# A change to a kernel

A Trainium2 kernel in raw Bass. Each change is traced through the code before it is run; then its result is given, and at the end why.

## The inputs

From the reference program:

~~~python
D_MODEL = 1024
BATCH = 1
SEQ = 512
DEPTH = 2
DEC_BATCH = 8
DEC_SEQ = 8
PAST_LEN = 4096
PAGE_SIZE = 128
N_EVEN = (DEPTH + 1) // 2
N_ODD = DEPTH // 2
HALF = D_MODEL // 2
MLSTM_HEADS = 4
MLSTM_HD = HALF // MLSTM_HEADS
RWKV_HD = 64
RWKV_HEADS = HALF // RWKV_HD
RWKV_W_LORA = 64
RWKV_A_LORA = 64
RWKV_G_LORA = 128
GLA_HEADS = 4
GLA_DK = HALF // 2 // GLA_HEADS
GLA_DV = HALF // GLA_HEADS
GLA_QK = GLA_HEADS * GLA_DK
GLA_GATE_RANK = 16
GLA_TAU = 16.0
S5_CH = HALF
S5_GROUP = 16
S5_GROUPS = S5_CH // S5_GROUP
S5_P = 64
D_FF = ((8 * D_MODEL // 3 + 255) // 256) * 256
CONV_W = 3
CHUNK = 64
EPS = 1e-6
RWKV_LN_EPS = 64e-5
M_INIT = -1e30
MLSTM_COLS = 4 * HALF + 2 * MLSTM_HEADS
RWKV_COLS = 3 * HALF + RWKV_W_LORA + RWKV_A_LORA + RWKV_G_LORA
EVEN_COLS = MLSTM_COLS + RWKV_COLS
GLA_COLS = 2 * GLA_QK + 2 * HALF + GLA_GATE_RANK
ODD_COLS = GLA_COLS + S5_CH
kernel_name = 'hybrid_mlstm_rwkv7_gla_s5_step'
~~~

The reference program's inputs, by name, type and shape:

~~~text
x_prompt: float32 [1, 512, 1024]
x_sample: float32 [8, 8, 1024]
state_mlstm_C: float32 [1, 8, 4, 128, 128]
state_mlstm_n: float32 [1, 8, 4, 128]
state_mlstm_m: float32 [1, 8, 4]
state_rwkv_S: float32 [1, 8, 8, 64, 64]
state_rwkv_shift: float32 [1, 8, 1792]
state_gla_S: float32 [1, 8, 4, 64, 128]
state_s5_re: float32 [1, 8, 32, 64]
state_s5_im: float32 [1, 8, 32, 64]
state_ffn_conv: float32 [2, 8, 2, 5632]
norm_mix: float32 [2, 1024]
norm_ffn: float32 [2, 1024]
norm_final: float32 [1024]
e_w_in: float32 [1, 1024, 3848]
e_b_if: float32 [1, 8]
e_mu: float32 [1, 1792]
e_w0: float32 [1, 512]
e_w_up: float32 [1, 64, 512]
e_a0: float32 [1, 512]
e_a_up: float32 [1, 64, 512]
e_g_up: float32 [1, 128, 512]
e_k_k: float32 [1, 512]
e_k_a: float32 [1, 512]
e_r_k: float32 [1, 512]
e_ln_m_g: float32 [1, 512]
e_ln_r_g: float32 [1, 512]
e_ln_r_b: float32 [1, 512]
e_w_out: float32 [1, 1024, 1024]
o_w_in: float32 [1, 1024, 2064]
o_a_up: float32 [1, 16, 256]
o_a_b: float32 [1, 256]
o_ln_g: float32 [1, 512]
o_lam_re: float32 [1, 32, 64]
o_lam_im: float32 [1, 32, 64]
o_log_step: float32 [1, 32]
o_b_re: float32 [1, 32, 64, 16]
o_b_im: float32 [1, 32, 64, 16]
o_c_re: float32 [1, 32, 16, 64]
o_c_im: float32 [1, 32, 16, 64]
o_d: float32 [1, 512]
o_w_glu: float32 [1, 512, 512]
o_w_out: float32 [1, 1024, 1024]
f_w_up: float32 [2, 1024, 5632]
f_conv_w: float32 [2, 3, 5632]
f_conv_b: float32 [2, 5632]
f_w_down: float32 [2, 2816, 1024]
~~~

## The kernel

This version passes the check below. Parts that the changes do not touch are left out, as marked.

~~~python
from contextlib import ExitStack
import numpy as np
import concourse.bass as bass
from concourse import mybir
from concourse.alu_op_type import AluOpType as ALU
F32 = mybir.dt.float32
ACT = mybir.ActivationFunctionType
AX = mybir.AxisListType
P = 128
D_MODEL, SEQ, DEC_BATCH, DEC_SEQ = 1024, 512, 8, 8
HALF = D_MODEL // 2
NSAMP = DEC_BATCH * DEC_SEQ
T = SEQ + NSAMP
TH = T // 2
KT = D_MODEL // P
D_FF = ((8 * D_MODEL // 3 + 255) // 256) * 256
FT = D_FF // P
# ... lines 18 to 21 left out
L = 128
LR = 64
NCH = SEQ // L
NCR = SEQ // LR
SG, SC, SP = 32, 16, 64
BL = 8
NB = T // BL
NBP = SEQ // BL
GRANK, GLA_TAU = 16, 16.0
# ... lines 31 to 37 left out
E_TILES = 30
O_TILES = 16
ADDS = ("e_out", "down0", "o_out", "down1")
# ... lines 41 to 46 stand in the diff
                  ("o_in", O_TILES), ("o_out", 8), ("ffn1", 2 * FT), ("down1", 8)):
    USE[_name] = _u
# ... lines 49 to 51 left out
for _name, _n in (("norm_mix", 16), ("norm_ffn", 16), ("norm_final", 8), ("mu", 14), ("w0", 4), ("a0", 4),
                  ("k_k", 4), ("k_a", 4), ("r_k", 4), ("ln_m_g", 4), ("ln_r_g", 4), ("ln_r_b", 4),
                  ("a_b", 2), ("o_ln_g", 4), ("o_d", 4), ("sgn", 1), ("b_if", 1)):
# ... lines 55 to 61 left out
for _name, _n in (("ident", 128), ("ones", 128), ("headones", 128), ("scan128", T), ("scan64", T),
                  ("mneg", 128), ("mneg_s", 64), ("gla", GLEV * 128), ("gla_s", 4 * 64),
                  ("rk", 5 * 64), ("rk_s", 5 * 64), ("seq", 8), ("idpair", 64), ("sel", 4 * 128)):
# ... lines 65 to 79 left out
    s, tt = i[:, None], i[None]
# ... lines 81 to 99 left out
class Chain:
    def __init__(self, eng, sem):
        self.eng, self.sem, self.n, self.i, self.per = eng, sem, 0, None, 0
    def __call__(self, ins):
        ins.then_inc(self.sem, 1)
        self.n += 1
        if self.i is None:
# ... lines 107 to 116 stand in the diff
    ctx = ExitStack()
# ... lines 118 to 123 stand in the diff
            def __init__(self):
                self.made = {}
            def __call__(self, name):
                if name not in self.made:
                    self.made[name] = sem(name)
# ... lines 129 to 137 stand in the diff
        ext = sb("ext", P, 2, 2 + SEQ + 10 * DEC_BATCH)
# ... lines 139 to 154 stand in the diff
            return v.rearrange(f"p ({' '.join(names)}) -> p {' '.join(names)}", **dict(zip(names[1:], shape[1:])))
# ... lines 156 to 161 left out
        ident, ones, headones = c_("ident", 128), c_("ones", 128), c_("headones", 128)
        sel = c_("sel", 512, 4).rearrange("p (h n) -> p h n", h=4)
        seqmask = c_("seq", 8)
        def tt(eng, out, a, b, op):
            return eng.tensor_tensor(out, a, b, op)
        def stt(out, a, s, b, op0, op1):
            return nc.vector.scalar_tensor_tensor(out=out, in0=a, scalar=s, in1=b, op0=op0, op1=op1)
        def bc(v, axis, n):
            v = v.unsqueeze(axis)
            shape = list(v.shape)
            shape[axis] = n
# ... lines 173 to 178 stand in the diff
        lora = at(W0, 2, 512)
        wif = at(W0 + 1024, KT, 36)
# ... lines 181 to 185 left out
        W2 = W1 + 8 * T
# ... lines 187 to 201 left out
        wlm = at(W4 + 128, 4, 8)
# ... lines 203 to 209 stand in the diff
        rkp = at(W1, 4, T)
# ... lines 211 to 214 left out
        PF = at(X0 + 1536, 2, 4, 64)
# ... lines 216 to 222 left out
        UVm = dring[:, 0:4096].rearrange("p (a q j n) -> p a q j n", a=2, q=4, j=8)
        actv = at(0, FT, T)
# ... lines 225 to 234 stand in the diff
        def all_free(eng, name, n):
            for s in range(2):
                eng.wait_ge(FREE[s], (USE[name] + n) // 2 + 1)
# ... lines 238 to 240 left out
        wad = at(10048, KT, GRANK)
# ... lines 242 to 263 left out
        ZZ = at(21504, 2, SG, NB)
# ... lines 265 to 268 left out
        gt = at(24064, SG, SC)
# ... lines 270 to 276 stand in the diff
        x0st = dring[:, 0:256].rearrange("p (g j) -> p g j", g=SG)
        x0sw = dring[:, 4352:4608].rearrange("p (g j) -> p g j", g=SG)
        SO = dring[:, 4608:4896].rearrange("p (g j) -> p g j", g=SG)
        st1 = dring[:, 4896:5152].rearrange("p (g j) -> p g j", g=SG)
        st2 = dring[:, 5152:5408].rearrange("p (g j) -> p g j", g=SG)
        tab = sqf[:, 0:768].rearrange("p (k g) -> p k g", g=SG)
        cur = sqf[:, 768:960].rearrange("p (a k g) -> p a k g", a=2, k=3)
# ... lines 284 to 292 left out
        def odd_sp(sp, stream, out):
# ... lines 294 to 297 left out
            sp.wait_ge(S("proj_done"), USE["o_in"] + O_TILES)
# ... lines 299 to 302 left out
            sp.dma_start(o["sG"], SSg).then_inc(S("sG_written"), 16)
            sp.wait_ge(S("ycat"), 12)
# ... lines 305 to 311 stand in the diff
                         up.rearrange("p a s b -> p a (s b)")).then_inc(S("u_scratched"), 16)
# ... lines 313 to 318 left out
            sp.wait_ge(S("s5_kc"), 8)
# ... lines 320 to 325 stand in the diff
            yv = y_scr.rearrange("(g c) t b -> t c g b", c=SC)
            for t in range(BL):
                sp.dma_start(yv[t], Yb[SC * t:SC * t + SC]).then_inc(S("y_scratched"), 16)
# ... lines 329 to 345 stand in the diff
            pool.wait_ge(S("s5_lam"), 1)
            neg = v_("sgn")
            chain(G.tensor_scalar(Gy[:, :, 0, :], BC4[:, 2], neg, -1.0, ALU.mult, ALU.mult))
            chain(G.tensor_scalar(gsw[:, 0], BC4[:, 3], neg, None, ALU.mult))
            for k in range(BL):
                g, sw, nsw = Gy[:, :, k, :], gsw[:, k % 2], gsw[:, (k + 1) % 2]
                r, i = bc(lr, 2, SC), bc(lis, 2, SC)
                chain(tt(G, Gy[:, :, k + 1, :], g, r, ALU.mult))
                chain(tt(G, gt, sw, i, ALU.mult))
                chain(tt(G, Gy[:, :, k + 1, :], Gy[:, :, k + 1, :], gt, ALU.subtract))
                chain(tt(G, nsw, sw, r, ALU.mult))
                chain(tt(G, gt, g, i, ALU.mult))
                tt(G, nsw, nsw, gt, ALU.add).then_inc(S("s5_g"), 1)
# ... lines 359 to 372 stand in the diff
                    last = mm(PP[2 + t][:, a, 0:TH], aup[:, t * P:(t + 1) * P], adown[:, a * TH:(a + 1) * TH])
# ... lines 374 to 377 left out
            for c in range(NCH + 1):
                n, c0 = (L, L * c) if c < NCH else (NSAMP, SEQ)
# ... lines 380 to 453 left out
            for b in range(8):
                if b >= 2:
                    pe.wait_ge(S("s5_zc"), b - 1)
                for e in range(4):
# ... lines 458 to 464 stand in the diff
                for e in range(4):
# ... lines 466 to 471 left out
            pe.wait_ge(S("glu_in"), 16)
            for m in range(4):
                for a in range(2):
                    for k in range(4):
# ... lines 476 to 485 stand in the diff
            evac("o_in", 2, 6, ACT.Copy, zo[:, 2:8, :])
            evac("o_in", 8, 4, ACT.Silu, zo[:, 8:12, :])
# ... lines 488 to 504 left out
            for c in range(NCH + 1):
                n, c0 = (L, L * c) if c < NCH else (NSAMP, SEQ)
# ... lines 507 to 516 left out
                act.sem_inc(S("hn_src"), 1)
# ... lines 518 to 524 stand in the diff
            A(t_c, t_c, ACT.Sin).then_inc(S("s5_trig"), 1)
            for b in range(8):
                act.wait_ge(S("s5_ft"), b + 1)
                A(FZT[:, 4 * b:4 * b + 4, :].rearrange("p a b -> p (a b)"), bank(b % 2), ACT.Copy).then_inc(
# ... lines 529 to 534 left out
            for b in range(8):
                act.wait_ge(S("s5_z"), b + 1)
                A(ZZ[:, 0, 4 * b:4 * b + 4, :].rearrange("p a b -> p (a b)"), bank(4 + b % 2)[:, 0:4 * NB],
                  ACT.Copy).then_inc(S("s5_zc"), 1)
            for b in range(8):
                act.wait_ge(S("s5_y"), b + 1)
                A(Yb[:, 4 * b:4 * b + 4, :].rearrange("p a b -> p (a b)"), bank(6 + b % 2)[:, 0:4 * NB],
                  ACT.Copy).then_inc(S("s5_yc"), 1)
# ... lines 543 to 545 left out
# ... lines 546 to 553 stand in the diff
                la, b_ = LA[:, t, :], BC[:, t, :]
                chain(stt(la, la, 0.0, b_, ALU.min, ALU.subtract))
# ... lines 556 to 626 left out
            for t in range(2):
# ... lines 628 to 630 left out
                tt(V, s4, s4, PP[t][:, :, :], ALU.add).then_inc(S("gs_st"), 1)
            head_norm("gn", zo[:, 0:4, :], LAX, GDV, mean=False)
            dve.wait_ge(S("sG_written"), 16)
            for h in range(4):
                stt(hT[:, h, :], zo[:, h, :], v_("o_ln_g", h), zo[:, 8 + h, :], ALU.mult,
                    ALU.mult).then_inc(S("ycat"), 1)
            dve.wait_ge(S("ycat"), 12)
# ... lines 638 to 644 stand in the diff
# ... lines 645 to 651 left out
                if shift:
# ... lines 653 to 659 stand in the diff
# ... lines 660 to 710 left out
            with dve.Fori(0, NBP // 2) as i:
                chain.loop(i, 8)
                for e in range(2):
                    z = ZZ[:, :, :, bass.ds(2 * i + e, 1)].rearrange("p k g a -> p k (g a)")
# ... lines 715 to 727 stand in the diff
# ... lines 728 to 731 left out
# ... lines 732 to 750 stand in the diff
                sp.dma_start(o[name], src).then_inc(S("out_written"), 16)
            sp.dma_start(cst[:], d["consts"]).then_inc(S("consts_in"), 16)
# ... lines 753 to 755 left out
            sp.dma_start(wif, d["w_if"]).then_inc(S("e_small_in"), 16)
# ... lines 757 to 773 left out
            sp.dma_start(o["sC"], Csf).then_inc(S("sC_written"), 16)
# ... lines 775 to 778 left out
            sp.wait_ge(S("rs_st"), 1)
# ... lines 780 to 786 stand in the diff
            if do_odd:
                odd_sp(sp, stream, out)
# ... lines 789 to 814 stand in the diff
                for k in range(KT):
                    pe.wait_ge(S("sq_ready"), 8 * n + k + 1)
# ... lines 817 to 844 stand in the diff
# ... lines 845 to 853 left out
            def mlstm():
# ... lines 855 to 870 left out
                for c in range(NCH + 1):
                    n, c0 = (L, L * c) if c < NCH else (NSAMP, SEQ)
# ... lines 873 to 928 left out
            def rwkv():
# ... lines 930 to 1088 left out
                for p in range(RP):
                    pe.wait_ge(S("rw_bonusc"), p + 1)
                    for a in range(2):
                        last = mm(PP[p][:, a, 0:TH], lora[:, 1, p * P:(p + 1) * P], zr[:, 13, a * TH:(a + 1) * TH])
# ... lines 1093 to 1118 stand in the diff
        def _(act):
            A = nc.scalar.activation
            chain = Chain(act, S("act_chain"))
            def norm(n):
                for k in range(KT):
                    if n == 0:
                        act.wait_ge(S("x_in"), 16 * KT)
                    else:
                        act.wait_ge(FREE[k % 2], USE[ADDS[n - 1]] // 2 + k // 2 + 2)
                    if 8 * n + k >= 2:
                        act.wait_ge(S("sq_used"), 8 * n + k - 1)
# ... lines 1130 to 1135 stand in the diff
                        act.wait_ge(S("proj_done"), 2 * i + (USE[name] + j0 + s + 1))
                        out = dst[:, bass.ds(2 * i + s, 1), :].rearrange("p a n -> p (a n)")
                        A(halves(out), pair(s), func, scale=scale).then_inc(FREE[s], 1)
            def to_ext(s, lead):
                e = ext[:, s, :]
                A(e[:, lead:lead + TH], PP[s][:, 0, 0:TH], ACT.Copy)
                A(e[:, lead + TH:lead + SEQ], PP[s][:, 1, 0:SEQ - TH], ACT.Copy)
                samp = e[:, lead + SEQ:lead + SEQ + (8 + lead) * 8].rearrange("p (j n) -> p j n", j=8)
                return A(samp[:, :, lead:lead + 8],
                         PP[s][:, 1, SEQ - TH:TH].rearrange("p (j n) -> p j n", j=8), ACT.Copy)
            def head_norm(nm, src, sqs, n, eps, mean=True):
                for h in range(4):
                    act.wait_ge(S("hn_xc" if mean else "hn_src"), HN[nm] + h + 1)
                    A(sqs[:, h, :], src[:, h, :], ACT.Square).then_inc(S("hn_sq"), 1)
                for h in range(4):
                    act.wait_ge(S("hn_var"), HN[nm] + h + 1)
# ... lines 1152 to 1165 stand in the diff
            chain(A(halves(r_f), PP[2][32:36, :, 0:TH], ACT.Identity, bias=v_("b_if", rows=4, r0=32)))
# ... lines 1167 to 1182 left out
            for c in range(NCH + 1):
                n, c0 = (L, L * c) if c < NCH else (NSAMP, SEQ)
# ... lines 1185 to 1231 left out
            for c in range(NCR + 1):
                if c >= 2:
                    act.wait_ge(S("rk_s"), c - 1)
                for q in range(2):
                    act.wait_ge(S("rk_tok"), 2 * c + q + 1)
                    A(tok[:, c % 2, 2 * q:2 * q + 2, :, :].rearrange("p a b c -> p (a b c)"), bank(4)[:, 0:384],
                      ACT.Copy).then_inc(S("rk_tokc"), 1)
# ... lines 1239 to 1242 left out
            r1_copy(NCR)
# ... lines 1244 to 1254 stand in the diff
        def _(dve):
            V = nc.vector
            chain = Chain(dve, S("dve_chain"))
            def norm(n, vname, k0, out=None):
                dve.wait_ge(S("rms_sqrt"), n + 1)
                chain(V.reciprocal(rstd[:, :], rstd[:, :]))
# ... lines 1261 to 1266 stand in the diff
                        dve.wait_ge(S("proj_done"), 2 * i + (USE[name] + s + 1))
                        x = xT[:, bass.ds(2 * i + s, 1), :].rearrange("p a n -> p (a n)")
                        tt(V, halves(x), pair(s), halves(x), ALU.add).then_inc(FREE[s], 1)
            def head_norm(nm, src, sqs, n, mean=True):
# ... lines 1271 to 1275 left out
                for h in range(4):
# ... lines 1277 to 1288 stand in the diff
                        samp = e[:, 2 + SEQ:2 + SEQ + 80].rearrange("p (j n) -> p j n", j=8)
                        par = convp[:, l, :].rearrange("p (t s k) -> p t s k", s=2, k=4)[
                            :, bass.ds(i, 1), s, :].rearrange("p a k -> p (a k)")
                        cin = convin.rearrange("p (t s) k -> p t s k", s=2)[:, bass.ds(i, 1), s, :].rearrange(
                            "p a k -> p (a k)").rearrange("p (j n) -> p j n", j=8)
                        cout = convout.rearrange("p (t s) k -> p t s k", s=2)[:, bass.ds(i, 1), s, :].rearrange(
                            "p a k -> p (a k)")
                        chain(V.tensor_copy(samp[:, :, 0:2], cin))
                        c = cv[:, s, :]
                        cs = c[:, SEQ:T].rearrange("p (j n) -> p j n", j=8)
                        V.tensor_scalar(c[:, 0:SEQ], e[:, 0:SEQ], par[:, 0:1], par[:, 3:4], ALU.mult, ALU.add)
                        chain(V.tensor_scalar(cs, samp[:, :, 0:8], par[:, 0:1], par[:, 3:4], ALU.mult, ALU.add))
                        for k in (1, 2):
                            stt(c[:, 0:SEQ], e[:, k:k + SEQ], par[:, k:k + 1], c[:, 0:SEQ], ALU.mult, ALU.add)
                            ins = stt(cs, samp[:, :, k:k + 8], par[:, k:k + 1], cs, ALU.mult, ALU.add)
                            if k == 1 or s == 0:
                                chain(ins)
                            else:
                                ins.then_inc(S("gate_conv"), 1)
                        V.tensor_copy(cout[:, 0:2], e[:, SEQ:SEQ + 2])
                        V.tensor_copy(cout[:, 2:18].rearrange("p (j n) -> p j n", j=8),
                                      samp[:, :, 8:10]).then_inc(S(f"ext_free{s}"), 1)
# ... lines 1311 to 1317 stand in the diff
                chain(V.tensor_tensor_scan(r_B, c_("scan128", T, 4), r_f, 0.0, ALU.mult, ALU.add))
                dve.wait_ge(S("e_small_in"), 80)
# ... lines 1320 to 1375 left out
            def mlstm():
# ... lines 1377 to 1386 left out
                for c in range(NCH + 1):
                    n, c0 = (L, L * c) if c < NCH else (NSAMP, SEQ)
# ... lines 1389 to 1475 left out
            def rwkv():
# ... lines 1477 to 1485 left out
                def level(c, k):
                    top = 5 if c < NCR else 2
                    for q in range(2):
# ... lines 1489 to 1494 left out
                        else:
                            dst = new[:, :, 1, :] if k < top else PF[:, c % 2, 2 * q:2 * q + 2, :]
# ... lines 1497 to 1537 left out
                for p in range(RP):
                    dve.wait_ge(S("rw_gate"), p + 1)
                    tt(V, halves(hT[:, 4 + p, :]), halves(yr[:, p, :]), pair(p), ALU.mult).then_inc(S("ycat"), 1)
            sq_tmp = sq
            for s in range(2):
                dve.sem_inc(FREE[s], 1)
            dve.wait_ge(S("vec_in"), 16)
# ... lines 1545 to 1562 stand in the diff
def _tiles(w):
# ... lines 1564 to 1569 left out
def host_arrays(x_prompt, x_sample, state_mlstm_C, state_mlstm_n, state_mlstm_m, state_rwkv_S, state_rwkv_shift,
# ... lines 1571 to 1585 left out
    wif = np.zeros((D_MODEL, 36), np.float32)
    wif[:, 0:4], wif[:, 32:36] = w[:, m4:m4 + 4], w[:, m4 + 4:m4 + 8]
    d["w_if"] = wif.reshape(KT, P, 36).transpose(1, 0, 2)
    d["w_down"] = np.concatenate([_tiles(a) for a in f_w_down])
# ... lines 1590 to 1661 left out
    return tuple(np.ascontiguousarray(a) for a in out)
~~~

## The check

Each version is built for the chip and then run in the instruction-level simulator with its race detector on. The run must end, and the outputs must be finite and agree with the reference within bounds. A version can fail by a data race, a semaphore race, a deadlock, NaN or inf, wrong values, a read of memory that it has not written, or a refusal by the build. The simulator fills memory that was never written with NaN and refuses most reads of bytes that still belong to an earlier tile.

## Change 1, to the kernel above

~~~diff
--- before.py
+++ after.py
@@ -41,6 +41,17 @@
 RUNS = {"e_in": (0, E_TILES), "e_out": (30, 8), "ffn0": (38, 2 * FT),
         "o_in": (38 + 2 * FT, O_TILES), "o_out": (54 + 2 * FT, 8), "ffn1": (62 + 2 * FT, 2 * FT)}
 W_TILES = 62 + 4 * FT
+DCH = ((0, 8), (8, 7), (15, 7))
+CHUNK0 = {}
+_u = 0
+for _name, _n in (("e_in", E_TILES), ("e_out", 8), ("ffn0", 2 * FT), ("down0", 24),
+                  ("o_in", O_TILES), ("o_out", 8), ("ffn1", 2 * FT), ("down1", 24)):
+    CHUNK0[_name] = _u
+    _u += _n
+SPLIT = {"e_in": 0, "e_out": 1, "ffn0": 2, "o_in": 3, "o_out": 4, "ffn1": 5}
+NEXT = {"e_in": "e_out", "e_out": "ffn0", "ffn0": "down0", "down0": "o_in", "o_in": "o_out", "o_out": "ffn1",
+        "ffn1": "down1", "down1": None}
+AHEAD = FT - KT
 USE = {}
 _u = 0
 for _name, _n in (("e_in", E_TILES), ("e_out", 8), ("ffn0", 2 * FT), ("down0", 8),
@@ -107,10 +118,12 @@
             self.eng.wait_ge(self.sem, self.n)
         else:
             self.eng.wait_ge(self.sem, self.i * self.per + self.n)
-    def loop(self, i, per):
+    def loop(self, i, per, first=0):
         self.i, self.per, self.start = i, per, self.n
+        self.n -= per * first
+        self.first = first
     def end_loop(self, times):
-        assert self.n - self.start == self.per, (self.n - self.start, self.per)
+        assert self.n + self.per * self.first - self.start == self.per, (self.n - self.start, self.per)
         self.n = self.start + self.per * times
         self.i = None
 def program(nc, d, o, stages):
@@ -118,6 +131,10 @@
     with ctx:
         def sb(name, *shape):
             return ctx.enter_context(nc.sbuf_tensor(name, list(shape), F32))
+        def both(name, *shape):
+            with nc.sbuf_tensor(name + "_r", list(shape), mybir.dt.float32r) as rounded:
+                pass
+            return sb(name, *shape), rounded
         def sem(name):
             return ctx.enter_context(nc.semaphore(name))
         class Sems:
@@ -129,9 +146,9 @@
                 return self.made[name]
         S = Sems()
         xT = sb("xT", P, KT, T)
-        hT = sb("hT", P, KT, T)
+        hT, hT_r = both("hT", P, KT, T)
         w_ring = sb("w_ring", P, 2, KT * P)
-        down_ring = sb("down_ring", P, 2, FT * P)
+        dual, dual_r = both("dual", P, 5632)
         cst = sb("cst", P, NCONST)
         vec = sb("vec", P, NVEC)
         convp = sb("convp", P, 2, CONVC)
@@ -139,16 +156,21 @@
         rstd = sb("rstd", P, T)
         sq = sb("sq", P, 2, T)
         NA = 28600
+        R0, R1_ = (0, 12672), (15896, 12672)
+        with nc.sbuf_tensor("arena_r0", [P, R0[1]], mybir.dt.float32r) as arena_r0:
+            with nc.sbuf_tensor("gap", [P, R1_[0] - R0[1]], F32):
+                with nc.sbuf_tensor("arena_r1", [P, R1_[1]], mybir.dt.float32r) as arena_r1:
+                    pass
         arena = sb("arena", P, NA)
         PP = [ctx.enter_context(nc.psum_tensor(f"PP{i}", [P, 2, 512], F32)) for i in range(4)]
         def bank(b, n=512):
             return PP[b // 2][:, b % 2, 0:n]
         def pair(i):
             return PP[i][:, :, 0:TH]
-        def at(off, *shape):
+        def at(off, *shape, mem=None):
             n = int(np.prod(shape))
             assert off + n <= NA, (off, n)
-            v = arena[:, off:off + n]
+            v = (arena if mem is None else mem)[:, off:off + n]
             if len(shape) == 1:
                 return v
             names = [f"a{i}" for i in range(len(shape))]
@@ -173,6 +195,10 @@
             return v.to_broadcast(shape)
         def mm(out, lhsT, rhs, start=True, stop=True):
             return nc.tensor.matmul(out, lhsT, rhs, start=start, stop=stop)
+        def mm3(out, w, w_low, x, x_low, start, stop):
+            mm(out, w, x, start, False)
+            mm(out, w, x_low, False, False)
+            return mm(out, w_low, x, False, stop)
         zm = at(0, 16, T)
         zr = at(9216, 14, T)
         W0 = 9216 + 14 * T
@@ -203,7 +229,26 @@
         r_mp, r_rl, r_dec, r_m0, r_mo = (rsm[0:4, k, :] for k in range(5))
         Cs = hT[:, :, :].rearrange("p a b -> p (a b)")[:, 0:4128].rearrange("p (h j n) -> p h j n", h=4, j=8)
         Csf = hT[:, :, :].rearrange("p a b -> p (a b)")[:, 0:4128].rearrange("p (g n) -> p g n", n=129)
-        dring = down_ring[:, :, :].rearrange("p a b -> p (a b)")
+        dring = dual[:, :]
+        class Rounded:
+            def __init__(self, f, r):
+                self.f, self.r = f, r
+        def on(where, off, *shape):
+            n = int(np.prod(shape))
+            if where == DUAL:
+                return Rounded(at(off, *shape, mem=dual), at(off, *shape, mem=dual_r))
+            r, base = (arena_r0, 0) if off < R1_[0] else (arena_r1, R1_[0])
+            assert off - base + n <= R1_[1]
+            return Rounded(at(off, *shape), at(off - base, *shape, mem=r))
+        DUAL, ARENA = 0, 1
+        w_hi, w_lo = (on(DUAL, o, 2, KT * P) for o in (0, 2 * KT * P))
+        wif_hi = on(DUAL, 5248, KT, 36)
+        wif_lo = on(ARENA, W2 + 6 * T, KT, 36)
+        wad_hi, wad_lo = (on(DUAL, 5248 + KT * GRANK * k, KT, GRANK) for k in range(2))
+        H_HI = {"e_in": [on(ARENA, W2 + T * k, T) for k in range(6)] + [on(DUAL, 4096 + T * k, T)
+                                                                      for k in range(2)]}
+        for name_, off in (("e_out", 4608), ("ffn0", 15896), ("o_in", 22848), ("o_out", 4608), ("ffn1", 15896)):
+            H_HI[name_] = [on(ARENA, off + T * k, T) for k in range(KT)]
         Km = dring[0:64, 0:4096].rearrange("p (h j n) -> p h j n", h=4, j=8)
         AR = at(0, 4, 2, T)
         BK = at(4608, 4, 2, T)
@@ -225,10 +270,11 @@
         cv = at(12672, 3, T)
         convin = at(14400, 2 * FT, 16)
         convout = at(15104, 2 * FT, 18)
+        act_lo = on(ARENA, 0, FT, T)
+        act_hi = on(ARENA, 15896, FT, T)
         block = ctx.enter_context(nc.Block())
         do_odd = stages > 1
         WL = [S("w_landed0"), S("w_landed1")]
-        DL = [S("down_landed0"), S("down_landed1")]
         FREE = [S("psum_free0"), S("psum_free1")]
         runs = ["e_in", "e_out", "ffn0"] + (["o_in", "o_out", "ffn1"] if do_odd else [])
         last_tile = RUNS[runs[-1]][0] + RUNS[runs[-1]][1]
@@ -270,7 +316,7 @@
         XX = at(26112, SG, NB + 1)
         BC4 = at(26112, 4, SG, SC)
         up = dring[:, 0:4 * T].rearrange("p (a s b) -> p a s b", a=4, s=BL)
-        wglu = dring[:, 2304:4352].rearrange("p (k n) -> p k n", k=4)
+        wglu = at(9216, 4, HALF)
         LAX = at(14784, 4, T)
         Yf_tok = at(0, 4, T)
         sgl = at(2304, 4, T)
@@ -305,7 +351,6 @@
             sp.wait_ge(S("out_written"), 16 * 6)
             sp.dma_start(tab[:, 0:3, :], d["s5_lam"]).then_inc(S("s5_in"), 16)
             sp.dma_start(BC4, d["s5_bc"]).then_inc(S("s5_in"), 16)
-            sp.dma_start(wglu, d["w_glu"]).then_inc(S("glu_in"), 16)
             sp.dma_start(x0sw, d["s5_x0"][:, 1]).then_inc(S("x0_in"), 16)
             sp.wait_ge(S("s5_up"), 1)
             sp.dma_start(u_scr.rearrange("(a p) s b -> p a (s b)", p=P),
@@ -320,6 +365,7 @@
             for s in range(BL):
                 sp.dma_start(Mt[SC * s:SC * s + SC, :, SC * s:P], Kb[:, :, 0:P - SC * s]).then_inc(S("M_in"), 16)
             sp.wait_ge(S("s5_zc"), 8)
+            sp.dma_start(wglu, d["w_glu"]).then_inc(S("glu_in"), 16)
             for r in range(2):
                 sp.dma_start(ZZ[64 * r:64 * r + 64, 1], ZZ[64 - 64 * r:128 - 64 * r, 0]).then_inc(S("zsw_in"), 16)
             sp.wait_ge(S("s5_yc"), 8)
@@ -329,17 +375,20 @@
             sp.wait_ge(S("y_scratched"), 16 * BL)
             sp.dma_start(Yf.rearrange("p a s b -> p a (s b)"),
                          y_scr.rearrange("(a p) s b -> p a (s b)", p=P)).then_inc(S("Y_in"), 16)
-            sp.wait_ge(S("s5_so"), 1)
+            sp.wait_ge(S("s5_scan"), 1)
             out("s5", SO)
             stream("o_out")
+            sp.wait_ge(S("proj_done"), USE["ffn1"])
+            sp.wait_ge(S("out_written"), 16 * 7)
+            sp.dma_start(convin, d["conv_state"][1]).then_inc(S("convin_in"), 16)
             stream("ffn1")
+            stream("down1")
             for s in range(2):
                 sp.wait_ge(S(f"ext_free{s}"), 1 + 7 + 2 * FT)
             out("conv1", convout)
             sp.wait_ge(S("h_ready"), 40)
             out("y", hT[:])
-        def odd_pool(pool):
-            chain = Chain(pool, S("pool_chain"))
+        def odd_pool(pool, chain):
             G = nc.gpsimd
             pool.wait_ge(S("ycat"), 12)
             G.memset(Mt.rearrange("p a b -> p (a b)"), 0.0).then_inc(S("s5_mzero"), 1)
@@ -359,14 +408,15 @@
                 pool.wait_ge(S("s5_g"), k + 1)
         def odd_pe(pe, norm, project, head_norm):
             norm(2)
-            pe.wait_ge(S("h_ready"), 24)
-            pe.wait_ge(S("o_small_in"), 32)
+            pe.wait_ge(S("h_lo"), 32)
+            pe.wait_ge(S("small_split"), 2)
             for a in range(2):
+                h = slice(a * TH, (a + 1) * TH)
                 for k in range(KT):
-                    last = mm(PP[2][0:GRANK, a, 0:TH], wad[:, k, :], hT[:, k, a * TH:(a + 1) * TH], k == 0,
-                              k == KT - 1)
+                    last = mm3(PP[2][0:GRANK, a, 0:TH], wad_hi.r[:, k, :], wad_lo.r[:, k, :],
+                               H_HI["o_in"][k].r[:, h], hT_r[:, k, h], k == 0, k == KT - 1)
             last.then_inc(S("ad_done"), 1)
-            project("o_in", hT)
+            project("o_in")
             pe.wait_ge(S("ad_copied"), 1)
             for t in range(2):
                 for a in range(2):
@@ -458,7 +508,7 @@
                     last = mm(bank(4 + b % 2)[:, e * NB:(e + 1) * NB], FZT[:, 4 * b + e, :], Ub[:, 4 * b + e, :])
                 last.then_inc(S("s5_z"), 1)
             pe.wait_ge(S("M_in"), 16 * BL)
-            pe.wait_ge(S("s5_scan"), 1)
+            pe.wait_ge(S("s5_scan"), 2)
             for b in range(8):
                 if b >= 2:
                     pe.wait_ge(S("s5_yc"), b - 1)
@@ -476,10 +526,10 @@
                         last = mm(PP[m][:, a, 0:TH], wglu[:, k, m * P:(m + 1) * P], Yf_tok[:, k, a * TH:(a + 1) * TH],
                                   k == 0, k == 3)
                 last.then_inc(S("s5_glu"), 1)
-            pe.wait_ge(S("ycat"), 16)
-            project("o_out", hT)
-        def odd_act(act, A, chain, norm, evac, head_norm):
+            project("o_out")
+        def odd_act(act, A, chain, norm, evac, head_norm, split_h):
             norm(2)
+            split_h("o_in")
             act.wait_ge(S("ad_done"), 1)
             A(halves(adown), PP[2][0:GRANK, :, 0:TH], ACT.Copy).then_inc(S("ad_copied"), 1)
             evac("o_in", 0, 2, ACT.Copy, zo[:, 0:2, :], GDK ** -0.5)
@@ -518,7 +568,7 @@
             head_norm("gn", zo[:, 0:4, :], LAX, GDV, EPS, mean=False)
             act.wait_ge(S("ycat"), 12)
             act.wait_ge(S("s5_in"), 32)
-            A(t_s, l_st, ACT.Exp).then_inc(S("s5_step"), 1)
+            A(t_s, l_st, ACT.Exp).then_inc(S("s5_trig"), 1)
             act.wait_ge(S("s5_ab"), 1)
             A(t_er, t_a, ACT.Exp)
             A(t_s, t_s, ACT.Sin)
@@ -546,8 +596,10 @@
             for m in range(4):
                 act.wait_ge(S("s5_glu"), m + 1)
                 A(halves(sgl[:, m, :]), pair(m), ACT.Sigmoid).then_inc(S("s5_sig"), 1)
-        def odd_dve(dve, V, chain, norm, residual, head_norm):
+            split_h("o_out")
+        def odd_dve(dve, V, chain, norm, residual, head_norm, split_h):
             norm(2, "norm_mix", 8)
+            split_h("o_in")
             dve.wait_ge(S("out_written"), 16 * 5)
             for t in range(2):
                 dve.wait_ge(S("gl_sp"), t + 1)
@@ -638,7 +690,7 @@
             for k in range(4):
                 last = V.tensor_copy(up[:, k], zo[:, 12 + k, :].rearrange("p (b s) -> p s b", s=BL))
             last.then_inc(S("s5_up"), 1)
-            dve.wait_ge(S("s5_step"), 1)
+            dve.wait_ge(S("s5_trig"), 1)
             chain(tt(V, t_a, l_re, t_s, ALU.mult))
             chain(tt(V, t_b, l_im, t_s, ALU.mult))
             for out, shift in ((t_s, 0.0), (t_c, np.pi / 2)):
@@ -653,7 +705,7 @@
                     ins.then_inc(S("s5_ab"), 1)
                 else:
                     chain(ins)
-            dve.wait_ge(S("s5_trig"), 1)
+            dve.wait_ge(S("s5_trig"), 2)
             chain(tt(V, lr, t_er, t_c, ALU.mult))
             chain(tt(V, li, t_er, t_s, ALU.mult))
             V.tensor_scalar(lis, li, v_("sgn"), None, ALU.mult).then_inc(S("s5_lam"), 1)
@@ -715,13 +767,13 @@
                     dst = XX[:, :, bass.ds(2 * i + e + 1, 1)].rearrange("p g a -> p (g a)")
                     step(cur[:, e], cur[:, 1 - e], z, dst)
                 chain.end_loop(NBP // 2)
-            V.tensor_copy(SO[:, :, 0], cur[:, 0, 0, :]).then_inc(S("s5_end"), 1)
+            V.tensor_copy(SO[:, :, 0], cur[:, 0, 0, :])
             dve.wait_ge(S("x0_in"), 32)
             x0 = x0st
             tt(V, st1, x0, bc(lr8, 2, 8), ALU.mult)
             chain(tt(V, st2, x0sw, bc(lis8, 2, 8), ALU.mult))
             chain(tt(V, st1, st1, st2, ALU.add))
-            tt(V, SO[:, :, 1:9], st1, ZZ[:, 0, :, NBP:NB], ALU.add).then_inc(S("s5_so"), 1)
+            tt(V, SO[:, :, 1:9], st1, ZZ[:, 0, :, NBP:NB], ALU.add).then_inc(S("s5_scan"), 1)
             V.tensor_copy(XX[:, :, NBP:NB], x0).then_inc(S("s5_scan"), 1)
             dve.wait_ge(S("Y_in"), 16)
             dve.wait_ge(S("s5_y"), 8)
@@ -732,19 +784,50 @@
             for m in range(4):
                 dve.wait_ge(S("s5_sig"), m + 1)
                 tt(V, hT[:, 4 + m, :], Yf_tok[:, m, :], sgl[:, m, :], ALU.mult).then_inc(S("ycat"), 1)
+            split_h("o_out")
             residual("o_out")
         @block.sync
         def _(sp):
             def stream(name):
-                t0, n = RUNS[name]
-                n = min(n, last_tile - t0 - 2)
-                if n <= 0:
+                c0 = CHUNK0[name]
+                if name in RUNS:
+                    t0, n = RUNS[name]
+                    with sp.Fori(0, (n - 2) // 2) as i:
+                        for s in range(2):
+                            sp.wait_ge(S("w_split"), 2 * i + (c0 + s + 1))
+                            sp.dma_start(w_ring[:, s, :], d["w"][bass.ds(2 * i + (t0 + 2 + s), 1)].rearrange(
+                                "a p n -> p (a n)")).then_inc(WL[s], 16)
+                    done = c0 + n
+                else:
+                    l = int(name[4:])
+                    def load(e, i):
+                        tile, j = e // 3, e % 3
+                        k0, nk = DCH[j]
+                        if i is None:
+                            sp.wait_ge(S("w_split"), c0 + e - 1)
+                            src = d["w_down"][8 * l + tile, :, k0 * P:(k0 + nk) * P]
+                        else:
+                            sp.wait_ge(S("w_split"), 6 * i + (c0 + e - 1))
+                            src = d["w_down"][bass.ds(2 * i + (8 * l + tile), 1), :, k0 * P:(k0 + nk) * P].rearrange(
+                                "a p n -> p (a n)")
+                        sp.dma_start(w_ring[:, e % 2, 0:nk * P], src).then_inc(WL[e % 2], 16)
+                    with sp.Fori(0, 3) as i:
+                        for e in range(2, 8):
+                            load(e, i)
+                    for e in range(20, 24):
+                        load(e, None)
+                    done = c0 + 24
+                nxt = NEXT[name]
+                if nxt is None:
                     return
-                with sp.Fori(0, n // 2) as i:
-                    for s in range(2):
-                        sp.wait_ge(S("proj_done"), 2 * i + (USE[name] + s + 1))
-                        sp.dma_start(w_ring[:, s, :], d["w"][bass.ds(2 * i + (t0 + 2 + s), 1)].rearrange(
-                            "a p n -> p (a n)")).then_inc(WL[s], 16)
+                for s in range(2):
+                    sp.wait_ge(S("w_split"), done + s - 1)
+                    if nxt in RUNS:
+                        sp.dma_start(w_ring[:, s, :], d["w"][RUNS[nxt][0] + s]).then_inc(WL[s], 16)
+                    else:
+                        k0, nk = DCH[s]
+                        sp.dma_start(w_ring[:, s, 0:nk * P], d["w_down"][8 * int(nxt[4:]), :, k0 * P:(k0 + nk) * P]
+                                     ).then_inc(WL[s], 16)
             nout = [0]
             def out(name, src):
                 nout[0] += 16
@@ -780,7 +863,10 @@
             sp.dma_start(o["sS"], SS).then_inc(S("sS_written"), 16)
             stream("e_out")
             sp.wait_ge(S("sS_written"), 16)
+            sp.wait_ge(S("proj_done"), USE["ffn0"])
+            sp.dma_start(convin, d["conv_state"][0]).then_inc(S("convin_in"), 16)
             stream("ffn0")
+            stream("down0")
             for s in range(2):
                 sp.wait_ge(S(f"ext_free{s}"), 1 + 7 + FT)
             out("conv0", convout)
@@ -789,26 +875,59 @@
             if not do_odd:
                 all_free(sp, "down0", 8)
                 out("y", xT[:])
-            sp.wait_ge(S("sC_written"), 16)
+            for n in ("sC_written", "sS_written", "sG_written"):
+                sp.wait_ge(S(n), 16)
             sp.wait_ge(S("out_written"), nout[0])
         @block.gpsimd
         def _(pool):
+            G = nc.gpsimd
+            chain = Chain(pool, S("pool_chain"))
+            def split(w, hi, lo, sem):
+                chain(G.tensor_copy(hi.r, w))
+                tt(G, lo.r, w, hi.f, ALU.subtract).then_inc(sem, 1)
+            def chunk(s, n=KT * P):
+                hi, lo = (Rounded(v.f[:, s, 0:n], v.r[:, s, 0:n]) for v in (w_hi, w_lo))
+                split(w_ring[:, s, 0:n], hi, lo, S("w_split"))
+            def project(name, first=0):
+                with pool.Fori(first, RUNS[name][1] // 2) as i:
+                    chain.loop(i, 2, first)
+                    for s in range(2):
+                        pool.wait_ge(WL[s], 16 * i + 16 * (CHUNK0[name] // 2 + 1))
+                        pool.wait_ge(S("proj_done"), 2 * i + (USE[name] + s - 1))
+                        chunk(s)
+                    chain.end_loop(RUNS[name][1] // 2 - first)
             def down(l):
-                pool.wait_ge(S("proj_done"), USE["e_out" if l == 0 else "o_out"] + 8)
-                if l == 1:
-                    pool.wait_ge(S("out_written"), 16 * 7)
-                pool.dma_start(convin, d["conv_state"][l]).then_inc(S("convin_in"), 16)
-                for s in range(2):
-                    pool.dma_start(down_ring[:, s, :], d["w_down"][8 * l + s]).then_inc(DL[s], 16)
-                with pool.Fori(0, 3) as i:
-                    for s in range(2):
-                        pool.wait_ge(S("proj_done"), 2 * i + (USE[f"down{l}"] + s + 1))
-                        pool.dma_start(down_ring[:, s, :], d["w_down"][bass.ds(2 * i + (8 * l + 2 + s), 1)].rearrange(
-                            "a p n -> p (a n)")).then_inc(DL[s], 16)
+                pool.wait_ge(S("proj_done"), USE[f"down{l}"] - 1)
+                with pool.Fori(0, 4) as i:
+                    chain.loop(i, 6)
+                    for e in range(6):
+                        tile, j = e // 3, e % 3
+                        pool.wait_ge(WL[e % 2], 48 * i + 16 * (CHUNK0[f"down{l}"] // 2 + e // 2 + 1))
+                        if j == 1:
+                            pool.wait_ge(S("proj_done"), 2 * i + (USE[f"down{l}"] + tile))
+                        else:
+                            pool.wait_ge(S("chunk_used"), 4 * i + (16 * l + 2 * tile + (j == 2)))
+                        chunk(e % 2, DCH[j][1] * P)
+                    chain.end_loop(4)
+            pool.wait_ge(S("e_small_in"), 16 * 5)
+            split(wif, wif_hi, wif_lo, S("small_split"))
+            for s in range(2):
+                pool.wait_ge(WL[s], 16)
+                chunk(s)
+            project("e_in", 1)
+            pool.wait_ge(S("rs_st"), 1)
+            project("e_out")
+            project("ffn0")
             down(0)
-            if do_odd:
-                odd_pool(pool)
-                down(1)
+            pool.wait_ge(S("chunk_used"), 16)
+            pool.wait_ge(S("o_small_in"), 32)
+            split(wad, wad_hi, wad_lo, S("small_split"))
+            project("o_in")
+            odd_pool(pool, chain)
+            pool.wait_ge(S("s5_scan"), 2)
+            project("o_out")
+            project("ffn1")
+            down(1)
         @block.tensor
         def _(pe):
             def norm(n):
@@ -817,28 +936,38 @@
                     for a in range(2):
                         last = mm(PP[3][:, a, 0:TH], ones, sq[:, k % 2, a * TH:(a + 1) * TH], k == 0, k == KT - 1)
                     last.then_inc(S("sq_used"), 1)
-            def project(name, rhs):
+            def project(name):
                 t0, n = RUNS[name]
+                pe.wait_ge(S("h_lo"), 8 * (SPLIT[name] + 1))
                 with pe.Fori(0, n // 2) as i:
                     for s in range(2):
-                        pe.wait_ge(WL[s], 16 * i + 16 * (t0 // 2 + 1))
+                        pe.wait_ge(S("w_split"), 2 * i + (CHUNK0[name] + s + 1))
                         pe.wait_ge(FREE[s], i + (USE[name] // 2 + 1))
                         for a in range(2):
+                            h = slice(a * TH, (a + 1) * TH)
                             for k in range(KT):
-                                last = mm(PP[s][:, a, 0:TH], w_ring[:, s, k * P:(k + 1) * P],
-                                          rhs[:, k, a * TH:(a + 1) * TH], k == 0, k == KT - 1)
+                                c = slice(k * P, (k + 1) * P)
+                                last = mm3(PP[s][:, a, 0:TH], w_hi.r[:, s, c], w_lo.r[:, s, c],
+                                           H_HI[name][k].r[:, h], hT_r[:, k, h], k == 0, k == KT - 1)
                         last.then_inc(S("proj_done"), 1)
             def down(l):
-                pe.wait_ge(S("act_ready"), FT * (l + 1))
+                c0 = CHUNK0[f"down{l}"]
                 with pe.Fori(0, 4) as i:
                     for s in range(2):
-                        pe.wait_ge(DL[s], 16 * i + 16 * (4 * l + 1))
                         pe.wait_ge(FREE[s], i + (USE[f"down{l}"] // 2 + 1))
-                        for a in range(2):
-                            for k in range(FT):
-                                last = mm(PP[s][:, a, 0:TH], down_ring[:, s, k * P:(k + 1) * P],
-                                          actv[:, k, a * TH:(a + 1) * TH], k == 0, k == FT - 1)
-                        last.then_inc(S("proj_done"), 1)
+                        for j, (k0, nk) in enumerate(DCH):
+                            c = (3 * s + j) % 2
+                            pe.wait_ge(S("w_split"), 6 * i + (c0 + 3 * s + j + 1))
+                            pe.wait_ge(S("act_lo"), FT * l + (AHEAD if k0 + nk <= AHEAD else FT if k0 + nk == FT
+                                                              else k0 + nk))
+                            for a in range(2):
+                                h = slice(a * TH, (a + 1) * TH)
+                                for k in range(k0, k0 + nk):
+                                    b = slice((k - k0) * P, (k - k0 + 1) * P)
+                                    last = mm3(PP[s][:, a, 0:TH], w_hi.r[:, c, b], w_lo.r[:, c, b],
+                                               act_hi.r[:, (k + KT) % FT, h], act_lo.r[:, k, h], k == 0,
+                                               k == FT - 1)
+                            last.then_inc(S("proj_done" if j == 2 else "chunk_used"), 1)
             def head_norm(nm, src, sqs, avg, mean=True):
                 if mean:
                     for h in range(4):
@@ -1093,26 +1222,25 @@
                     last.then_inc(S("rw_gate"), 1)
             pe.wait_ge(S("consts_in"), 16)
             norm(0)
-            pe.wait_ge(S("h_ready"), 8)
-            pe.wait_ge(S("e_small_in"), 16 * 5)
+            pe.wait_ge(S("h_lo"), 8)
+            pe.wait_ge(S("small_split"), 1)
             for a in range(2):
+                h = slice(a * TH, (a + 1) * TH)
                 for k in range(KT):
-                    last = mm(PP[2][0:36, a, 0:TH], wif[:, k, :], hT[:, k, a * TH:(a + 1) * TH], k == 0, k == KT - 1)
+                    last = mm3(PP[2][0:36, a, 0:TH], wif_hi.r[:, k, :], wif_lo.r[:, k, :],
+                               H_HI["e_in"][k].r[:, h], hT_r[:, k, h], k == 0, k == KT - 1)
             last.then_inc(S("gates_done"), 1)
-            project("e_in", hT)
+            project("e_in")
             mlstm()
             rwkv()
-            pe.wait_ge(S("ycat"), 8)
-            project("e_out", hT)
+            project("e_out")
             norm(1)
-            pe.wait_ge(S("h_ready"), 16)
-            project("ffn0", hT)
+            project("ffn0")
             down(0)
             if do_odd:
                 odd_pe(pe, norm, project, head_norm)
                 norm(3)
-                pe.wait_ge(S("h_ready"), 32)
-                project("ffn1", hT)
+                project("ffn1")
                 down(1)
                 norm(4)
         @block.scalar
@@ -1130,6 +1258,14 @@
                     A(sq[:, k % 2, :], xT[:, k, :], ACT.Square).then_inc(S("sq_ready"), 1)
                 act.wait_ge(S("sq_used"), 8 * n + 8)
                 A(halves(rstd[:, :]), pair(3), ACT.Sqrt, scale=1.0 / D_MODEL, bias=EPS).then_inc(S("rms_sqrt"), 1)
+            def split_h(name):
+                q = SPLIT[name]
+                for k in range(KT):
+                    if name[1:] == "_out":
+                        act.wait_ge(S("ycat"), (0 if name == "e_out" else 8) + k + 1)
+                    else:
+                        act.wait_ge(S("h_ready"), 8 * {"e_in": 0, "ffn0": 1, "o_in": 2, "ffn1": 3}[name] + k + 1)
+                    A(H_HI[name][k].r, hT[:, k, :], ACT.Copy).then_inc(S("h_hi"), 1)
             def evac(name, j0, n, func, dst, scale=1.0):
                 with act.Fori(0, n // 2) as i:
                     for s in range(2):
@@ -1152,14 +1288,25 @@
                     A(halves(sqs[:, h, :]), pair(h), ACT.Sqrt, scale=1.0 / n, bias=eps).then_inc(S("hn_std"), 1)
             def ffn(l):
                 base = USE[f"ffn{l}"]
-                with act.Fori(0, FT) as i:
-                    for s in range(2):
-                        act.wait_ge(S("proj_done"), 2 * i + (base + s + 1))
-                        act.wait_ge(S(f"ext_free{s}"), i + (1 + 7 + FT * l))
-                        to_ext(s, 2).then_inc(FREE[s], 1)
-                    act.wait_ge(S("gate_conv"), i + (1 + FT * l))
-                    A(cv[:, 2, :], cv[:, 1, :], ACT.Silu).then_inc(S("silu_done"), 1)
+                for first, end in ((0, AHEAD), (AHEAD, FT)):
+                    with act.Fori(first, end) as i:
+                        for s in range(2):
+                            act.wait_ge(S("proj_done"), 2 * i + (base + s + 1))
+                            act.wait_ge(S(f"ext_free{s}"), i + (1 + 7 + FT * l))
+                            to_ext(s, 2).then_inc(FREE[s], 1)
+                        act.wait_ge(S("gate_conv"), i + (1 + FT * l))
+                        A(cv[:, 2, :], cv[:, 1, :], ACT.Silu).then_inc(S("silu_done"), 1)
+                        if end == AHEAD:
+                            act.wait_ge(S("act_ready"), i + (1 + FT * l))
+                            src, dst = (v[:, bass.ds(i + o, 1), :].rearrange("p a n -> p (a n)")
+                                        for v, o in ((actv, 0), (act_hi.r, KT)))
+                            A(dst, src, ACT.Copy).then_inc(S("act_hi"), 1)
+                act.wait_ge(S("proj_done"), base + 2 * FT)
+                for k in range(AHEAD, FT):
+                    act.wait_ge(S("act_ready"), k + 1 + FT * l)
+                    A(act_hi.r[:, k - AHEAD, :], actv[:, k, :], ACT.Copy).then_inc(S("act_hi"), 1)
             norm(0)
+            split_h("e_in")
             act.wait_ge(S("vec_in"), 16)
             act.wait_ge(S("gates_done"), 1)
             A(halves(r_i), PP[2][0:4, :, 0:TH], ACT.Identity, bias=v_("b_if", rows=4))
@@ -1244,11 +1391,15 @@
             u_copy(NCR)
             y_copy(NCR)
             head_norm("rn", yr, AR[:, :, 0, :], RHD, RWKV_EPS)
+            split_h("e_out")
             norm(1)
+            act.wait_ge(S("out_written"), 16 * 4)
+            split_h("ffn0")
             ffn(0)
             if do_odd:
-                odd_act(act, A, chain, norm, evac, head_norm)
+                odd_act(act, A, chain, norm, evac, head_norm, split_h)
                 norm(3)
+                split_h("ffn1")
                 ffn(1)
                 norm(4)
         @block.vector
@@ -1261,6 +1412,10 @@
                 for k in range(KT):
                     stt(hT[:, k, :], xT[:, k, :], v_(vname, k0 + k), rstd[:, :], ALU.mult,
                         ALU.mult).then_inc(S("h_ready"), 1)
+            def split_h(name):
+                for k in range(KT):
+                    dve.wait_ge(S("h_hi"), 8 * SPLIT[name] + k + 1)
+                    tt(V, hT_r[:, k, :], hT[:, k, :], H_HI[name][k].f, ALU.subtract).then_inc(S("h_lo"), 1)
             def residual(name):
                 with dve.Fori(0, 4) as i:
                     for s in range(2):
@@ -1277,12 +1432,9 @@
                     dve.wait_ge(S("hn_std"), HN[nm] + h + 1)
                     chain(V.reciprocal(sqs[:, h, :], sqs[:, h, :]))
                     chain(tt(V, src[:, h, :], src[:, h, :], sqs[:, h, :], ALU.mult))
-            def ffn(l):
+            def conv_pair(l, i):
                 base = USE[f"ffn{l}"] // 2
-                dve.wait_ge(S("convin_in"), 16 * (l + 1))
-                chain(V.memset(ext[:, :, 0:2], 0.0))
-                with dve.Fori(0, FT) as i:
-                    chain.loop(i, 7)
+                if True:
                     for s in range(2):
                         dve.wait_ge(FREE[s], i + (base + 2))
                         e = ext[:, s, :]
@@ -1311,7 +1463,23 @@
                     dve.wait_ge(S("silu_done"), i + (1 + FT * l))
                     out = actv[:, bass.ds(i, 1), :].rearrange("p a n -> p (a n)")
                     tt(V, out, cv[:, 0, :], cv[:, 2, :], ALU.mult).then_inc(S("act_ready"), 1)
-                    chain.end_loop(FT)
+            def ffn(l):
+                chain(V.memset(ext[:, :, 0:2], 0.0))
+                dve.wait_ge(S("convin_in"), 16 * (l + 1))
+                for first, end in ((0, AHEAD), (AHEAD, FT)):
+                    with dve.Fori(first, end) as i:
+                        chain.loop(i, 7, first)
+                        conv_pair(l, i)
+                        if end == AHEAD:
+                            dve.wait_ge(S("act_hi"), i + (1 + FT * l))
+                            lo, x, hi = (v[:, bass.ds(i + o, 1), :].rearrange("p a n -> p (a n)")
+                                         for v, o in ((act_lo.r, 0), (actv, 0), (act_hi.f, KT)))
+                            tt(V, lo, x, hi, ALU.subtract).then_inc(S("act_lo"), 1)
+                        chain.end_loop(end - first)
+                for k in range(AHEAD, FT):
+                    dve.wait_ge(S("act_hi"), k + 1 + FT * l)
+                    tt(V, act_lo.r[:, k, :], actv[:, k, :], act_hi.f[:, k - AHEAD, :],
+                       ALU.subtract).then_inc(S("act_lo"), 1)
             def mlstm_rows():
                 dve.wait_ge(S("ml_softplus"), 1)
                 chain(stt(r_f, r_f, 0.0, r_B, ALU.min, ALU.subtract))
@@ -1545,18 +1713,22 @@
             dve.wait_ge(S("consts_in"), 16)
             dve.wait_ge(S("x_in"), 16 * KT)
             norm(0, "norm_mix", 0)
+            split_h("e_in")
             mlstm_rows()
             token_shift()
             mlstm()
             rwkv_prep()
             rwkv()
+            split_h("e_out")
             residual("e_out")
             norm(1, "norm_ffn", 0)
+            split_h("ffn0")
             ffn(0)
             residual("down0")
             if do_odd:
-                odd_dve(dve, V, chain, norm, residual, head_norm)
+                odd_dve(dve, V, chain, norm, residual, head_norm, split_h)
                 norm(3, "norm_ffn", 8)
+                split_h("ffn1")
                 ffn(1)
                 residual("down1")
                 norm(4, "norm_final", 0)
~~~

### Trace

1. Hunks in order.
- Constants: `DCH`, `CHUNK0`, `SPLIT`, `NEXT`, `AHEAD`.
- `Chain.loop` gains `first`.
- `both` gives float32r aliases. `hT_r` appears, `dual` (5632) replaces `down_ring` (2*2816), and `arena_r0`/`arena_r1` overlay the arena.
- `mm3`, `on`, `w_hi`, `w_lo`, `wif_hi/lo`, `wad_hi/lo`, `H_HI`, `act_lo`, `act_hi`.
- `wglu` moves to arena 9216.
- SP: `convin` load, new `stream` on `w_split`, final waits.
- Odd part: `s5_step` becomes `s5_trig`, `s5_so` becomes `s5_scan`, `s5_end` goes.
- Pool splits weights. PE uses `mm3` and `chunk_used`. ACT and DVE gain `split_h` and split activations.

2. Addresses. FT = 22 and T = 576, so act_lo covers 0..12672, the same bytes as `actv`. `cv` covers 12672..14400, `convin` ends at 15104, `convout` at 15896, and act_hi ends at 28568, below 28600. The overlays start at 0 and 12672+3224 = 15896, matching `R1_`. In `dual`, w_hi is 0..2048, w_lo ..4096, two H_HI rows ..5248, wif_hi ..5536, and wad_hi/lo 5248..5504. All fit, and SBUF shrinks by 5632 words minus nothing new of size, since the dual buffer has half of the old 2*22*128 = 5632 words only if the old size was doubled.

3. Correction to step 2: the old ring was 2*22*128 = 5632 words, the same as `dual`. SBUF use is unchanged, because the aliases are released before the real tensor is taken.

4. Does `Chain.loop` with `first` wait for true values? Pool before `project("e_in", 1)`: one wif split and two chunks give n = 3. The loop sets n = 1. At i = 1 the first chain waits 2*1+2 = 4, the fourth increment. The assertion is 3+2-3 = 2 = per, and the end value is 3+28 = 31 = 1+30. DVE's second ffn loop starts at 14 with n lowered by 98, and the first loop already added 98. `conv_pair` chains 4+3 = 7. These counts agree.

5. Can `w_ring` be overwritten early? CHUNK0 is 0, 30, 38, 82, 106, 122, 130, 174, all even. The RUNS stream loads slot s after `w_split` reaches c0+2i+s+1, which is the chunk there before. For e_in, i = 0 waits 1 and 2; the last trip i = 13 waits 27 and 28; the next run's loads wait 29 and 30. In down, load e waits c0+e-1, i.e. chunk e-2 split. Three trips of six cover e = 2..19, then 20..23 follow, tile 6 first. Each WL increment is consumed by the split before the next DMA on that semaphore, so no count mixes two loads.

6. Can Pool overwrite `w_hi[s]` under PE? Project waits proj_done USE+2i+s-1: e_out's first slot waits 29 (tile 28 used slot 0), then 30. In down, j=0 of tile 2 waits chunk_used 4, covering tile 1's j=1. j=1 waits proj_done USE+tile, covering the previous tile's j=2. j=2 waits 2*tile+1, covering its own j=0. Tile 0 rests on `proj_done >= USE-1`. After down0, `chunk_used >= 16` covers chunk 22 and the o_in wait of 90 covers chunk 23. WL in down: 48 per trip is three loads per parity. Closed.

7. Does `dual` collide with `dring` users? Km and UVm use 0..4096. They come after e_in's weights on DVE's program, past token_shift. Pool waits `rs_st` before e_out; the last reader of UVm is in lines left out. In the odd part Pool waits `s5_scan >= 2`, and the second increment is the copy that reads `x0st`, so w_hi may take 0..256. SO is at 4608, outside w_hi and w_lo.

8. h splits. ACT copies hT to H_HI, and DVE waits h_hi then subtracts in place into hT_r. PE waits h_lo 8*(SPLIT+1): 8, 16, 24, 32, 40, 48, the program order of all six on both engines. The h_ready multiples 0, 1, 2, 3 match norms 0..3. `y` uses hT after norm 4, unsplit. The removed ycat waits are carried by h_lo, since ACT waits ycat up to 8 and 16.

9. Activations. ffn's H_HI holds act_hi slots 0..7 while PE projects. For i = 0..13 ACT writes slots 8..21. Slots 0..7 are written only after proj_done base+44. PE reads (k+8)%22: k = 13 gives 21, k = 14 gives 0. Its act_lo waits are 14, 15, 22 plus 22l. Chunk 1 ends at k = 14, needing 15. ACT's act_ready wait needs DVE's product, which needs silu_done sent before it, so there is no cycle. The in-place act_lo follows ACT's read through act_hi.

10. PSUM. `mm3` starts a group only at its first product, per bank a, and down keeps both banks open without another start. The Trainium skill's PSUM page says that a start clears the bank's bits in the quadrants written; the two open groups sit in different banks. The rounding loss is confined to w_low*x_low, which is tiny.

11. Semaphore merges. s5_trig rises only from ACT: 1 after Exp, 2 after the last Sin, and DVE waits 1 then 2. s5_scan rises only from DVE: SP's 1 means SO done, PE's 2 means XX done. A hidden waiter on `s5_end` would hang; none is printed. `sG_written` is incremented in odd_sp, so the final wait ends with the odd part built.

12. Reused arena rows. H_HI ffn0 (15896..20504) is guarded by out_written 64; conv0 is the fifth output, so four precede it. Whether SS lies there is in lines left out. wglu at 9216 loads after s5_zc 8; H_HI o_out ends exactly at 9216. convin loads after proj_done USE of ffn, and for l = 1 also out_written 112, as the removed Pool code required.

13. Legality. GpSimd touches only SBUF. Every matmul float32r operand is written through a float32r view by Pool, ACT or DVE before the read.

14. Forecast: no printed line shows a fault. The riskiest access is act_hi slots 0..7 over the live H_HI rows, closed by `act.wait_ge(S("proj_done"), base + 2 * FT)`. The remaining doubt is the unseen arena layout and the placement of SS.

Verdict before the run: it passes the check (chance of passing: 67 in 100).

### Result

The version read memory that it had not written, or went out of bounds.

~~~text
RuntimeError: Attempt to read data for sbuf tensor dual (id: 11) accessed memory that's potentially conflicting with
  - dual_r (line 135, 
~~~

## Trying a fix

The message, cut after "line 135", refuses a read through `dual` of bytes that conflict with `dual_r`, its float32r alias from `both`. In Pool's `split`, `chain(G.tensor_copy(hi.r, w))` writes the high part through `dual_r`; the next line reads the same bytes back as `hi.f`, a view of `dual`. The bytes then belong to the alias, so the wait between them does not help. The first such read is likely the split of `wif` into `wif_hi`. The changed line at fault is the subtraction with `hi.f`. A repair has to read each high part through the tensor that wrote it. The same slip stands in DVE's `split_h` (`H_HI[name][k].f`) and twice in its `ffn` (`act_hi.f`). Reading `.r` there keeps the rounded writes that the matmuls need.

~~~diff
--- before.py
+++ after.py
@@ -885,5 +885,5 @@
             def split(w, hi, lo, sem):
                 chain(G.tensor_copy(hi.r, w))
-                tt(G, lo.r, w, hi.f, ALU.subtract).then_inc(sem, 1)
+                tt(G, lo.r, w, hi.r, ALU.subtract).then_inc(sem, 1)
             def chunk(s, n=KT * P):
                 hi, lo = (Rounded(v.f[:, s, 0:n], v.r[:, s, 0:n]) for v in (w_hi, w_lo))
@@ -1416,5 +1416,5 @@
                 for k in range(KT):
                     dve.wait_ge(S("h_hi"), 8 * SPLIT[name] + k + 1)
-                    tt(V, hT_r[:, k, :], hT[:, k, :], H_HI[name][k].f, ALU.subtract).then_inc(S("h_lo"), 1)
+                    tt(V, hT_r[:, k, :], hT[:, k, :], H_HI[name][k].r, ALU.subtract).then_inc(S("h_lo"), 1)
             def residual(name):
                 with dve.Fori(0, 4) as i:
@@ -1474,10 +1474,10 @@
                             dve.wait_ge(S("act_hi"), i + (1 + FT * l))
                             lo, x, hi = (v[:, bass.ds(i + o, 1), :].rearrange("p a n -> p (a n)")
-                                         for v, o in ((act_lo.r, 0), (actv, 0), (act_hi.f, KT)))
+                                         for v, o in ((act_lo.r, 0), (actv, 0), (act_hi.r, KT)))
                             tt(V, lo, x, hi, ALU.subtract).then_inc(S("act_lo"), 1)
                         chain.end_loop(end - first)
                 for k in range(AHEAD, FT):
                     dve.wait_ge(S("act_hi"), k + 1 + FT * l)
-                    tt(V, act_lo.r[:, k, :], actv[:, k, :], act_hi.f[:, k - AHEAD, :],
+                    tt(V, act_lo.r[:, k, :], actv[:, k, :], act_hi.r[:, k - AHEAD, :],
                        ALU.subtract).then_inc(S("act_lo"), 1)
             def mlstm_rows():
~~~

Every high part is now read by Pool, DVE and PE through the alias that wrote it, so the refused read is gone, and the values and counts stay as they were. The new risk is an elementwise instruction that takes one float32 and one float32r input. A larger one is a fault hidden so far, since the run stopped early: a float32 read of `hT`, `dual` or `arena` in a left-out line, or a race. Passing is somewhat likelier than not. Chance of passing: 66 in 100.

The patched version passed the check.

The run confirms that the four reads through `.r` satisfy the check, and that the mixed float32 and float32r inputs build and agree with the reference; it was not run on a chip. No hunk was tested alone. The patch only quiets the check: addresses, values, waits and order are as before, and no overlap or part of the change is given up. That `wif` is split first was a guess, marked as likely.

## Why change 1 failed

The simulator refuses most reads through one tensor of bytes last written through another that overlaps it, this one included, even when a wait orders the two. The cut message names the two tensors. That the last write decides is inferred from the run that passed: `hT` is still written and read under its own name after `hT_r` has written the same bytes. Before the change no float32r tensor overlaid these bytes: `down_ring` was one tensor, and `dring` was a view of it rather than a second tensor.

For this read only the checker objects. The Trainium skill's SBUF page describes an operand as a start address and steps, with no name; both names give the same bytes, and the chain wait orders write before read. The change of name satisfies the checker rather than mending a hazard.

The trace in hindsight. Step 13 holds for the matmul operands, but it stopped too soon. It checked that they are written through a float32r view and went no further. It did not take the new elementwise reads `hi.f`, `H_HI[name][k].f` and `act_hi.f`, and so assumed that two names for one range are interchangeable. The printed code held enough to list such reads: `Rounded` carries `f` and `r` as separate tensors, and no printed instruction writes a high part through `.f`. Step 3 counted the aliases only as space, and step 8 said that DVE subtracts without naming the view it reads.

Step 14 therefore named the wrong riskiest access, and its statement that no printed line shows a fault was false. Step 2's remark that SBUF shrinks was false too; step 3 gives the right equality. The patched version passed with the counts of steps 4, 5, 6 and 9 untouched.

To carry over. Where a change lays a second tensor over the same SBUF bytes, list for each read the tensor name of the last write, elementwise reads included. In this simulator most reads through the other name are refused even when address and order are right.
